# A change to a kernel

A Trainium2 kernel in Tile. Each change is traced through the code before it is run; then its result is given, and at the end why.

## The inputs

From the reference program:

~~~python
D_MODEL = 1024
BATCH = 1
SEQ = 512
DEPTH = 1
N_META = 16
ATTN_HEADS = 4
ATTN_HEAD_DIM = 64
ATTN_VALUE_DIM = 2 * ATTN_HEAD_DIM
ATTN_WIDTH = ATTN_HEADS * ATTN_VALUE_DIM
CONV_WIDTH = D_MODEL - ATTN_WIDTH
CONV_K = 3
MIX_WIDTH = ATTN_WIDTH + CONV_WIDTH
IN_PROJ_WIDTH = 3 * ATTN_WIDTH + 3 * CONV_WIDTH
N_EXPERTS = 16
EC_CAPACITY_FACTOR = 2
D_FF_EXPERT = 2 * D_MODEL
ROPE_THETA = 10000.0
Q_BLOCK = 128
NORM_EPS = 1e-6
DEPTH_2 = 2
CHUNK = 64
N_MEM = 256
N_A_LAYERS = DEPTH_2 // 2
N_B_LAYERS = DEPTH_2 - N_A_LAYERS
EPS = 1e-6
M_HEADS = 4
M_HEAD_DIM = D_MODEL // M_HEADS
M_WIDTH = M_HEADS * M_HEAD_DIM
CONV_W = 4
B_HEADS = 8
QK_NOPE = 128
QK_ROPE = 64
QK_HEAD = QK_NOPE + QK_ROPE
V_HEAD = 128
B_WIDTH = B_HEADS * V_HEAD
Q_LORA = 384
KV_LORA = 256
MEM_HEADS = 4
MEM_HEAD_DIM = 128
MEM_WIDTH = MEM_HEADS * MEM_HEAD_DIM
A_IN = 2 * M_WIDTH + 3 * M_WIDTH + 2 * M_HEADS + 2 * MEM_WIDTH
B_IN = Q_LORA + B_WIDTH + 2 * MEM_WIDTH
A_MIX = M_WIDTH + MEM_WIDTH
def setup_inputs(seed=0):
    out = dict(first_inputs(seed))
    for name, value in second_inputs(seed + 1).items():
        if name != "x":
            out[name + "_2"] = value
    return out
def setup_inputs(seed=0):
    import zlib
    import numpy as np
    out = dict(_drawn_inputs(seed))
    spreads = {}
    factors = {'lambda_q1': 8.0,
     'attn_subln_g': 4.578,
     'ffn_norm_g': 4.658,
     'a_norm_2': 6.581,
     'a_conv_b_2': 64.0,
     'a_ig_bias_2': 200.0,
     'a_h_norm_2': 8.0,
     'b_norm_2': 8.0,
     'b_q_lat_norm_2': 8.0,
     'b_q_gain_2': 8.0,
     'kv_norm_2': 8.0,
     'kv_lat_norm_2': 8.0,
     'k_gain_2': 8.0,
     'mem_norm_2': 8.0,
     'mem_q_gain_2': 8.0,
     'mem_k_gain_2': 8.0}
    for name, (base, spread) in spreads.items():
        noise = np.random.default_rng([zlib.crc32(name.encode()), seed]).standard_normal(out[name].shape)
        drawn = base * np.exp(spread * noise) if base else spread * noise
        out[name] = __import__('jax').numpy.asarray(drawn.astype(out[name].dtype))
    for name, factor in factors.items():
        out[name] = (out[name] * factor).astype(out[name].dtype)
    return out
~~~

## The kernel

This version passes the check below. Parts that the changes do not touch are left out, as marked.

~~~python
import math
from contextlib import ExitStack, nullcontext
import numpy as np
import concourse.bass as bass
import concourse.tile as tile
from concourse import mybir
F32 = mybir.dt.float32
F32R = mybir.dt.float32r
BF16 = mybir.dt.bfloat16
I32 = mybir.dt.int32
AF = mybir.ActivationFunctionType
OP = mybir.AluOpType
# ... lines 13 to 23 left out
def consts():
    p = np.arange(128)
    out = {}
    out["c_ident"] = np.eye(128, dtype=np.float32)
    inv = (10000.0 ** (-np.arange(0, 64, 2, dtype=np.float64) / 64)).astype(np.float32)
    ang = (np.arange(L, dtype=np.float32)[None, :] * inv[p % 32][:, None]).astype(np.float32)
    sgn = np.where((p // 32) % 2 == 0, -1.0, 1.0).astype(np.float32)[:, None]
    out["c_rope"] = np.stack([np.cos(ang), np.sin(ang) * sgn], 1).astype(np.float32)
    pos = np.zeros((128, 2, 5), np.float32)
    for t, (m, c0) in enumerate(XT):
        n = c0 + np.arange(m)
        pos[:m, 0, t], pos[:m, 1, t] = n // 16 * 16, n % 16
    slot = np.broadcast_to(np.arange(1, CAP + 1, dtype=np.float32), (128, CAP))
    sel = np.zeros((128, 4), np.float32)
    for h in range(4):
        sel[h::32, h] = 1.0
    ntri = np.where(p[None, :] > p[:, None], -1e30, 0.0).astype(np.float32)
    out["c_mask"] = np.concatenate([sel, ntri], 1)
    bm = np.where((p[:, None] < 64) & (p[None, :] >= 64), -1e30, 0.0)
    out["c_bmisc"] = np.concatenate([np.broadcast_to(inv, (128, 32)), bm], 1).astype(np.float32)
    out["c_iota"] = np.arange(128, dtype=np.float32)[None, :]
    out["c_misc"] = np.concatenate([pos.reshape(128, 10), slot], 1).astype(np.float32)
    return out
class Kern:
    def __init__(self, ctx, tc, A, dbg):
        self.ctx, self.tc, self.A, self.dbg = ctx, tc, A, dbg
        self.nc = tc.nc
        nc = self.nc
        self.n = 0
        self.cst = ctx.enter_context(tc.tile_pool(name="cst", bufs=1))
# ... lines 54 to 63 left out
    def load_vecs(self, pool):
# ... lines 65 to 74 left out
        for n, src in srcs.items():
            if src is None:
                continue
            k = src.shape[0] * src.shape[1] // 128
            nc.gpsimd.dma_start(rows[r:r + k], src.rearrange("a (c p) -> (a c) p", p=128))
# ... lines 80 to 82 left out
    def vecs(self, ps):
        pt = self.t(ps, [128, 512], F32, "T", 2)
        self.nc.tensor.transpose(pt[:, :128], self.vrows, self.ident)
# ... lines 86 to 93 left out
    def t(self, pool, shape, dt=F32, name=None, bufs=None):
        self.n += 1
        kw = {} if bufs is None else {"bufs": bufs}
        return pool.tile(shape, dt, name=name or f"t{self.n}", **kw)
    def stream(self, items):
        self.queue += items
    def w_dma(self):
# ... lines 101 to 103 left out
        src, shape, pool, bufs, gain = self.queue[i][:5]
        width, tag = 2048, "raw"
        if isinstance(pool, str):
            if ":" in pool:
                (pool, tag), width = pool.split(":"), 4 * L
# ... lines 109 to 120 left out
        self.nc.sync.dma_start(v, src)
        self.raws[i] = v
        return True
    def w_cv(self):
# ... lines 125 to 131 left out
        v = self.raws.pop(i)
# ... lines 133 to 137 left out
        for r in (slice(0, c), slice(c, a)):
# ... lines 139 to 143 left out
            with self.tc.issue_after(self.hold.ins) if self.hold is not None else nullcontext():
# ... lines 145 to 147 left out
                else:
                    for k in range(n):
                        self.split(hv[:, k], lv[:, k], v[:, r.start + k], gain[:, r.start + k:r.start + k + 1])
# ... lines 151 to 154 left out
    def w_get(self, ahead_cv=1, ahead_dma=4):
# ... lines 156 to 159 left out
        r = self.cvs.pop(i)
# ... lines 161 to 167 left out
    def split(self, h, l, src, gain=None):
        nc = self.nc
        if gain is None:
            nc.scalar.activation(h, src, AF.Copy)
            return nc.vector.tensor_sub(l, src, h.bitcast(F32))
        else:
            nc.scalar.activation(h, src, AF.Copy, scale=gain)
            return nc.vector.scalar_tensor_tensor(l, src, gain, h.bitcast(F32), op0=OP.mult, op1=OP.subtract)
    def mm(self, out, l, r, st, sp):
        self.last_mm = self.nc.tensor.matmul(out, l, r, start=st, stop=sp)
        if self.pin:
            self.tc.keep_in_program_order(self.last_mm)
    def tp(self, out, src, ident):
        i = self.nc.tensor.transpose(out, src, ident)
        if self.pin:
            self.tc.keep_in_program_order(i)
    def acc(self, out, terms):
        n = len(terms)
        for i, (l, r) in enumerate(terms):
            self.mm(out, l, r, i == 0, i == n - 1)
    def rsqrt(self, pool, v, name):
# ... lines 189 to 193 left out
        nc.vector.tensor_scalar(y.bitcast(I32), y.bitcast(I32), -1.0, float(0x5f3759df), op0=OP.mult, op1=OP.add)
        nc.vector.tensor_scalar_mul(v, v, -0.5)
        for _ in range(3):
            nc.vector.tensor_mul(t, y, y)
            nc.vector.tensor_mul(t, t, v)
            nc.vector.scalar_tensor_tensor(y, t, 1.5, y, op0=OP.add, op1=OP.mult)
        return y
    def rstd(self, pool, ms, n, name):
        p, k = ms.shape
        v = self.t(pool, [128, k], F32, name + "v", 2)[:p]
        self.nc.vector.tensor_scalar(v, ms, 1.0 / n, EPS, op0=OP.mult, op1=OP.add)
        return self.rsqrt(pool, v, name)
    def rsqrt_s(self, pool, v, name):
# ... lines 207 to 213 left out
        nc.vector.scalar_tensor_tensor(y, t, 1.5, y, op0=OP.add, op1=OP.mult)
        return y
    def rstd_a(self, pool, ms, n, name):
# ... lines 217 to 219 left out
        nc.scalar.activation(y, ms, AF.Ln, scale=1.0 / n, bias=self.eps[:p])
        nc.vector.tensor_scalar(v, ms, 1.0 / n, EPS, op0=OP.mult, op1=OP.add)
        nc.scalar.activation(y, y, AF.Exp, scale=-0.5)
        nc.vector.tensor_mul(t, y, y)
        nc.vector.scalar_tensor_tensor(t, t, -0.5, v, op0=OP.mult, op1=OP.mult)
        nc.vector.scalar_tensor_tensor(y, t, 1.5, y, op0=OP.add, op1=OP.mult)
        return y
class Halves:
    def __init__(self, t, n=4):
        self.t, self.n = t, n
    def __getitem__(self, ix):
        c, n = ix[1], self.n
        if isinstance(c, slice):
            h = c.start // n
            c = slice(c.start - n * h, c.stop - n * h)
# ... lines 235 to 237 left out
def chain(*gs_):
    for g in gs_:
        yield from g
# ... lines 241 to 254 left out
def block1(K):
# ... lines 256 to 258 left out
    ident = K.t(cst, [128, 128], F32, "ident")
    nc.scalar.dma_start(ident, A["c_ident"])
    K.ident = ident
    K.eps = K.t(cst, [128, 1], F32, "eps")
# ... lines 263 to 272 left out
    ps = ps_b1.__enter__()
# ... lines 274 to 284 left out
    nc.sync.dma_start(g_bc, A["mix_norm_g"].to_broadcast([128, D]))
# ... lines 286 to 295 left out
    def values(pair, w, t):
        m, c0 = XT[t]
        o = K.t(ps, [128, 512], F32, "P", 2)
        s = slice(pair * 256, pair * 256 + 256)
        if m < 128:
# ... lines 301 to 304 left out
            K.split(v_sb[0][:m, t, s], v_sb[1][:m, t, s], y)
            return
        K.acc(o[:m, :256], [(hT[a][:, k, c0:c0 + m], w[b][:, k, :]) for k in range(8) for a, b in TRIPLES])
        K.split(v_sb[0][:m, t, s], v_sb[1][:m, t, s], o[:m, :256])
# ... lines 309 to 311 left out
    for t in (0, 1, 4, 2, 3):
# ... lines 313 to 319 left out
        for hf in range(2):
            pt = K.t(ps, [128, 4, 128], F32, "T", 2)
            for c in range(4):
                cc = 4 * hf + c
                nc.tensor.transpose(pt[:, c, :m], hn[:m, cc * 128:(cc + 1) * 128], ident[:m, :m])
            cs = slice(4 * hf, 4 * hf + 4)
            K.split(hT[0][:, cs, c0:c0 + m], hT[1][:, cs, c0:c0 + m], pt[:, :, :m])
# ... lines 327 to 337 left out
    HALF = [slice(0, 264), slice(264, 528)]
# ... lines 339 to 347 left out
    def gen_qk(pair, which):
        w = K.w_get()
        for j in range(2):
            raw = K.t(p, [128, L], F32, "qraw", 2)
            sw = K.t(p, [128, L], F32, "sw", 2)
            t1 = K.t(p, [128, L], F32, "t1")
            def put(cs, o):
                nc.scalar.activation(raw[:, cs], o, AF.Copy)
                nc.vector.tensor_mul(t1[:, cs], raw[:, cs], rope[:, 0, cs])
            yield from proj_T(w, j, put)
            for b in range(4):
                nc.sync.dma_start(sw[32 * b:32 * b + 32], raw[32 * (b ^ 1):32 * (b ^ 1) + 32])
            nc.gpsimd.tensor_tensor(sw, sw, rope[:, 1], op=OP.mult)
            nc.vector.tensor_add(t1, t1, sw)
            if (which, 2 * pair + j) not in qk:
                qk[which, 2 * pair + j] = [K.t(p, [128, L], F32R, f"{which}{i}", 3) for i in range(2)]
            hl = qk[which, 2 * pair + j]
            K.split(hl[0], hl[1], t1, 0.125 if which == "q" else None)
    def gen_v(pair):
        w = K.w_get()
        for t in (0, 4, 1, 2, 3):
            values(pair, w, t)
            yield 2600
    def gen_conv(pair):
        ccs, us = [], []
        w = K.w_get()
        for j in range(2):
            c = K.t(p, [128, L], F32, "cc", 2)
            yield from proj_T(w, j, lambda cs, o: nc.scalar.activation(c[:, cs], o, AF.Copy))
            ccs.append(c)
        w = K.w_get()
        for j in range(2):
# ... lines 380 to 383 left out
            yield from proj_T(w, j, lambda cs, o: nc.vector.tensor_mul(u[:, cs.start + 1:cs.stop + 1], o, cv[:, cs]))
            wj = K.v("cw").rearrange("p (j c) -> p c j", j=3)[:, 2 * pair + j]
            nc.scalar.activation(cv, u[:, 0:L], AF.Copy, scale=wj[:, 0:1])
            nc.vector.scalar_tensor_tensor(cv, u[:, 1:L + 1], wj[:, 1:2], cv, op0=OP.mult, op1=OP.add)
            nc.vector.scalar_tensor_tensor(cv, u[:, 2:L + 2], wj[:, 2:3], cv, op0=OP.mult, op1=OP.add)
        w = K.w_get()
        for j in range(2):
            yield from proj_T(w, j, lambda cs, o: nc.vector.tensor_mul(mixed[:, 4 + 2 * pair + j, cs], o,
                                                                       ccs[j][:, cs]))
    def gen_attn(h):
# ... lines 394 to 397 left out
        def trans(a, t):
            m, c0 = XT[t]
            pt = K.t(ps, [128, 4, 128], F32, "T", 2)
            for kt in range(4):
                nc.tensor.transpose(pt[:, kt, :m], a[:m, XT[kt][1]:XT[kt][1] + 128], ident[:m, :m])
            K.split(aT[0][:, :, c0:c0 + m], aT[1][:, :, c0:c0 + m], pt[:, :, :m])
            if t == 4:
                pt = K.t(ps, [128, 4, 128], F32, "T", 2)
                nc.tensor.transpose(pt[:16, 0, :16], a[:16, 0:16], ident[:16, :16])
                K.split(aM[0][:, 0:16], aM[1][:, 0:16], pt[:16, 0, :16])
        pend = None
        for t in (4, 0, 1, 2, 3):
# ... lines 410 to 413 left out
            for i in range(2):
                r = slice(64 * i, 64 * i + 64)
                s = K.t(ps, [128, 2, 512], F32, "S", 2)
# ... lines 417 to 420 left out
                nc.scalar.activation(v2(e[:m]), s[:m, :, :264], AF.Exp, bias=mx[:m, i:i + 1], accum_out=sm[:m, i:i + 1])
# ... lines 422 to 427 left out
            nc.vector.scalar_tensor_tensor(es[0][:m], es[1][:m], rs[:m, 1:2], es[0][:m], op0=OP.mult, op1=OP.add)
# ... lines 429 to 437 left out
        for t in range(4):
            nc.tensor.transpose(pt[:16, t], am[:, t], ident)
        K.split(aM[0][:, 16:L], aM[1][:, 16:L], pt[:16].rearrange("p a b -> p (a b)"))
        yield 900
        o = K.t(ps, [128, 2, 512], F32, "S", 2)
        hs = slice(h * 128, h * 128 + 128)
# ... lines 444 to 454 left out
        for cs in HALF:
            s = K.t(ps, [128, 512], F32, "P", 2)[:, :264]
            K.mm(s, onesd, sq[:, cs], True, True)
            nc.scalar.activation(y[:, cs], s, AF.Ln, bias=K.eps)
            nc.vector.tensor_scalar_add(sq[:, cs], s, EPS)
        nc.scalar.activation(y, y, AF.Exp, scale=-0.5)
# ... lines 461 to 464 left out
        nc.vector.scalar_tensor_tensor(y, t, -3.0, y, op0=OP.add, op1=OP.mult)
        nc.vector.tensor_mul(mixed[:, h], mixed[:, h], y)
        yield 900
    run_gen(chain(gen_qk(0, "q"), gen_qk(0, "k")))
    lamv = K.t(p, [128, 4, 64], F32, "lamv")
    for i, n in enumerate(("lambda_q1", "lambda_q2", "lambda_k1", "lambda_k2")):
        nc.gpsimd.dma_start(lamv[:, i], A[n].to_broadcast([128, 64]))
# ... lines 472 to 487 left out
    K.p_pa = pa_b1
    route(K, mixed, pa)
def route(K, mixed, pa):
    nc, tc, A, ident = K.nc, K.tc, K.A, K.ident
    K.p_pm = tc.tile_pool(name="pm", bufs=1, side="right", reuse_waits="tile")
    K.pm = K.p_pm.__enter__()
    K.p_x1 = tc.tile_pool(name="ex1", bufs=1, side="right", reuse_waits="tile")
    K.pools["ex1"] = K.p_x1.__enter__()
    K.n0 = len(K.queue)
# ... lines 497 to 502 left out
    ps = ps_rt.__enter__()
    K.hn_d = nc.dram_tensor("hn_d", [L, D], F32, kind="Internal").ap()
    K.xs = [K.t(K.pm, [128, D], F32, f"x{t}") for t in range(4)]
# ... lines 506 to 509 left out
    K.iota = K.t(K.pm, [CAP, 128], F32, "iota")
# ... lines 511 to 595 left out
    K.mr_d = nc.dram_tensor("mr_d", [2, 128, 2, 512], F32, kind="Internal").ap()
    K.mk_d = nc.dram_tensor("mk_d", [2, 128, 4, 256], F32, kind="Internal").ap()
    K.mv_d = nc.dram_tensor("mv_d", [2, 128, 2, 512], F32, kind="Internal").ap()
# ... lines 599 to 608 left out
        K.hold = hi if n == 0 else None
        w = K.w_get()
        K.hold = None
# ... lines 612 to 630 left out
    K.p_pe = tc.tile_pool(name="ex", bufs=1, reuse_waits="tile")
# ... lines 632 to 639 left out
    src = affT
    nfull = (CAP - 1) // 8
    for _ in range(nfull):
        nc.vector.max(m8, src)
        nc.vector.match_replace(cur, m8, src, -1.0)
        src = cur
# ... lines 646 to 664 left out
        K.hold = nc.vector.tensor_tensor(oh[:m], misc[:m, 10:10 + CAP][:, None, :].to_broadcast([m, NE, CAP]),
                                sl[:m, t][:, :, None].to_broadcast([m, NE, CAP]), op=OP.is_equal)
# ... lines 667 to 681 left out
    xo = K.t(ps, [128, 512], F32, "R")
    xo = xo[:, :NE * 6].rearrange("p (e f) -> p e f", f=6)
    for e in range(NE):
        K.mm(xo[:CAP, e], xd[:, e], identr[:, 6 * e:6 * e + 6], True, True)
    K.idx = K.t(K.pm, [CAP, NE], I32, "idx")
    K.gate = K.t(K.pm, [CAP, NE], F32, "gate")
# ... lines 688 to 691 left out
    K.fi = K.t(K.pm, [CAP, 4, NE], F32, "fi")
    K.first = gather(K, 0)
    K.n_first = (K.n0 + K.n1, K.n0 + K.n1 + 2)
    nc.vector.tensor_add(K.gate, xs[:, :, 3], xs[:, :, 4])
    nc.vector.tensor_add(K.gate, K.gate, xs[:, :, 2])
    for t in range(4):
        nc.vector.tensor_scalar(K.fi[:, t], xs[:, :, 0], -float(NM + 128 * t), None, op0=OP.add)
# ... lines 699 to 703 left out
    mkv = [K.t(pc, [128, 2, 512], F32, n) for n in ("mk", "mv")]
    for j in range(4):
        hold, K.hold = K.hold, None if j < 2 else K.hold
        w = K.w_get(1 if j < 3 else 0, K.ring)
        K.hold = hold
        for t in range(2):
# ... lines 710 to 712 left out
            nc.scalar.activation(mkv[j // 2][:, t, j % 2 * 256:j % 2 * 256 + 256], o[:, :256], AF.Copy)
    for x, d in zip(mkv, (K.mr_d, K.mv_d)):
# ... lines 715 to 718 left out
def mem_load(K, gain, mt):
    K.nc.sync.dma_start(gain, K.A["mem_norm_2"][None, :].to_broadcast([128, D]))
    for t in range(2):
        K.nc.sync.dma_start(mt[t], K.A["mem_2"][0, 128 * t:128 * t + 128])
def mem_norm(K, p, gain, mt, ms, junk=None):
    junk = junk or K.t(p, [128, D], BF16, "junk")
    K.nc.scalar.activation(junk, mt, AF.Square, accum_out=ms)
    r = K.rstd(p, ms[:, :], D, "rs")
    K.nc.scalar.activation(mt, mt, AF.Copy, scale=r)
    K.nc.gpsimd.tensor_tensor(mt, mt, gain, op=OP.mult)
def mem_keys(K, p, l, mks):
    nc, A = K.nc, K.A
    gk = K.t(p, [128, 2, 128], F32, "mkg")
    nc.sync.dma_start(gk[:, 0], A["mem_k_gain_2"][l:l + 1].to_broadcast([128, 128]))
    nc.sync.dma_start(gk[:, 1], A["mem_q_gain_2"][l:l + 1].to_broadcast([128, 128]))
# ... lines 734 to 743 left out
    nc.gpsimd.tensor_tensor(mk, mk, r[:, :, None].to_broadcast([128, 8, 128]), op=OP.mult)
    nc.gpsimd.tensor_tensor(mk, mk, gk[:, 0:1].to_broadcast([128, 8, 128]), op=OP.mult)
    yield 0
def mem_keysT(K, p, ps, l, mk):
    nc = K.nc
    for t in range(2):
        mkT = K.t(p, [128, 4, 128], F32, "m_raw", 2)
        pt = K.t(ps, [128, 4, 128], F32, "T", 2)
        for i in range(4):
            nc.tensor.transpose(pt[:, i], mk[:, 4 * t + i], K.ident)
# ... lines 754 to 756 left out
def expert_items(K):
    A = K.A
    mkv = A["mem_w_kv_2"].rearrange("l (c p) n -> l p c n", p=128)
    mem = lambda l: [(mkv[l][:, :, 256 * j:256 * (j + 1)], (8, 256)) for j in range(4)]
# ... lines 761 to 774 left out
    K.ring = len(slots)
# ... lines 776 to 790 left out
def gather(K, e, xg=None):
    if e < K.ne:
        K.xg = K.t(K.pools["ex"], [CAP, D], F32, "xg") if xg is None else xg
        return K.nc.gpsimd.indirect_dma_start(out=K.xg, out_offset=None, in_=K.hn_d,
                                       in_offset=bass.IndirectOffsetOnAxis(ap=K.idx[:, e:e + 1], axis=0))
def experts(K):
    nc, tc, A, ident = K.nc, K.tc, K.A, K.ident
    ps_ex = tc.tile_pool(name="exps", bufs=1, space=PSUM, reuse_waits="tile")
    ps = ps_ex.__enter__()
# ... lines 800 to 804 left out
    def rows_66(src, dst):
        T = K.t(ps, [128, 2, 512], F32, "T")
        for c in range(8):
            K.tp(T[:, c // 4, (c % 4) * CAP:(c % 4 + 1) * CAP],
                                src[:, c * 128:(c + 1) * 128], ident[:CAP, :CAP])
        return K.split(dst[0], dst[1], T[:, :, :4 * CAP].rearrange("p a (c s) -> p a c s", s=CAP))
# ... lines 811 to 814 left out
    def gemm(o, x, kk, w, first, last):
        for c in range(2):
            k = kk + c
            for i, (a, b) in enumerate(TRIPLES):
                for n in range(2):
                    K.mm(o[:CAP, n], x(a, k), w[b][:, c, n * 512:(n + 1) * 512],
# ... lines 821 to 823 left out
    def sums(y, e, tags, after):
# ... lines 825 to 828 left out
        nc.vector.tensor_tensor(oh, K.iota[:, None, :].to_broadcast([CAP, 4, 128]),
                                K.fi[:, :, e:e + 1].to_broadcast([CAP, 4, 128]), op=OP.is_equal)
# ... lines 831 to 844 left out
    def mem_T(t):
        o = K.t(ps, [128, 2, 512], F32, "T")
        for c in range(8):
            K.tp(o[:, c // 4, c % 4 * 128:c % 4 * 128 + 128], K.mt[t][:, c * 128:c * 128 + 128], ident)
        if t == 0:
            K.memT = [K.t(K.pools["apre"], [128, 8, 256], F32R, f"memT{i}") for i in range(2)]
        K.split(*(x[:, :, 128 * t:128 * t + 128] for x in K.memT), o.rearrange("p a (c s) -> p (a c) s", s=128))
    xT = {}
    K.pin = True
    K.hold = gather_T(0)
    gather(K, 1)
    left = iter(())
    for e in range(K.ne):
        x = xT.pop(e)
# ... lines 859 to 901 left out
    K.pin = False
# ... lines 903 to 908 left out
        K.hold = K.last_y
# ... lines 910 to 919 left out
        K.hold = None
# ... lines 921 to 937 left out
def rows_T(K, ps, dst, src, cols):
    nc = K.nc
    for hf in range(2):
        pt = K.t(ps, [128, 4, 128], F32, "T", 2)
        for c in range(4):
            nc.tensor.transpose(pt[:, c], src[:, (4 * hf + c) * 128:(4 * hf + c + 1) * 128], K.ident)
        K.split(dst[0][:, 4 * hf:4 * hf + 4, cols], dst[1][:, 4 * hf:4 * hf + 4, cols], pt)
def mem_q(K, p, ps, w, hT, dst):
    nc, ident = K.nc, K.ident
# ... lines 947 to 949 left out
    for t in range(4):
        ts = slice(128 * t, 128 * t + 128)
# ... lines 952 to 958 left out
    nc.vector.tensor_scalar(v, ms, 128 * EPS, None, op0=OP.add)
    r = K.rsqrt(p, v, "m_rs").rearrange("p (t j) -> p t j", j=2)
    nc.vector.tensor_mul(q, q, r[:, :, :, None].to_broadcast([128, 4, 2, 128]))
    yield 0
    for j in range(2):
        o = K.t(ps, [128, 4, 128], F32, "T", 2)
        for t in range(4):
            nc.tensor.transpose(o[:, t], q[:, t, j], ident)
        d = dst(j)
        K.split(d[0], d[1], o)
# ... lines 969 to 973 left out
def mem_fetch(K, p, l, h, bufs=1, raw=("m_raw", 1)):
# ... lines 975 to 979 left out
    K.split(kv[0], kv[1], raw)
    return kv
def mem_attn(K, p, ps, kv, qT, dst, tp="m_pT"):
# ... lines 983 to 985 left out
    pT = [K.t(p, [128, 2, 512], F32R, f"{tp}{i}") for i in range(2)]
    for g in range(2):
        s = K.t(ps, [128, 2, 256], F32, "S", 2)
# ... lines 989 to 993 left out
        for t in range(2):
            nc.scalar.activation(e[:, t], s[:, t], AF.Exp, bias=st[:, 0, t:t + 1], accum_out=st[:, 1, t:t + 1])
        nc.vector.reciprocal(st[:, 2], st[:, 1])
        pt = K.t(ps, [128, 2, 2, 128], F32, "T", 2)
        for t in range(2):
            nc.scalar.activation(e[:, t], e[:, t], AF.Copy, scale=st[:, 2, t:t + 1])
            for c in range(2):
                nc.tensor.transpose(pt[:, c, t], e[:, t, 128 * c:128 * c + 128], K.ident)
        cols = slice(256 * g, 256 * g + 256)
        K.split(pT[0][:, :, cols], pT[1][:, :, cols], pt.rearrange("p c t s -> p c (t s)"))
        yield 1120
    o = K.t(ps, [128, 512], F32, "O", 1)
    K.acc(o, [(mvh[a][:, c], pT[b][:, c]) for c in range(2) for a, b in TRIPLES])
    nc.vector.scalar_tensor_tensor(dst, o, 0.5, dst, op0=OP.mult, op1=OP.mult)
    yield 1300
def silu2(K, p, dst, src):
    th = K.t(p, [128, 512], F32, "e", 3)
    K.nc.scalar.activation(th, src, AF.Tanh, scale=0.5)
    K.nc.vector.scalar_tensor_tensor(dst, th, 1.0, src, op0=OP.add, op1=OP.mult)
def softmax_T(K, p, ps, s, scale, nb):
# ... lines 1014 to 1022 left out
    nc.scalar.activation(e[:, :n], s, AF.Exp, bias=st[:, 1:2], scale=scale, accum_out=st[:, 2:3])
# ... lines 1024 to 1026 left out
    for c in range(nb):
        nc.tensor.transpose(pt[:, c], e[:, 128 * c:128 * c + 128], K.ident)
# ... lines 1029 to 1032 left out
def mm_part(K, acc, hT, k0, w, nk, first, last):
    for t in range(4):
        ts = slice(128 * t, 128 * t + 128)
        for k in range(nk):
            for i, (a, b) in enumerate(TRIPLES):
                K.mm(acc[t], hT[a][:, k0 + k, ts], w[b][:, k], first and k == 0 and i == 0,
# ... lines 1039 to 1041 left out
def out_proj(K, ps, mixed, his, rest, final):
    order = ORDER
    mh = [{}, {}]
    for c, hi in zip(order, his):
        mh[0][c], mh[1][c] = hi, rest(c)
        K.split(hi, mh[1][c], mixed(c))
    for n in range(4):
        acc = acc4(K, ps, 256)
        w = [K.w_get(0), K.w_get()]
        def part(t, cs):
            for c in cs:
                for i, (a, b) in enumerate(TRIPLES):
                    K.mm(acc[t], mh[a][c][:, 128 * t:128 * t + 128], w[c // 8][b][:, c % 8],
# ... lines 1055 to 1065 left out
def out_items(K, w):
    for n in range(4):
        ns = slice(256 * n, 256 * n + 256)
# ... lines 1069 to 1086 left out
def a_pre(K):
    nc, A, ident = K.nc, K.A, K.ident
    K.p_pre = K.tc.tile_pool(name="apre", bufs=1, side="right", reuse_waits="tile")
    p = K.pools["apre"] = K.p_pre.__enter__()
    K.ms = []
    K.gbc = K.t(p, [128, 2, D], F32, "gbc")
    nc.gpsimd.dma_start(K.gbc[:, 0], A["final_norm_g"][None, :].to_broadcast([128, D]))
    nc.gpsimd.dma_start(K.gbc[:, 1], A["a_norm_2"].to_broadcast([128, D]))
    K.gb = K.t(p, [4, 2], F32, "gb")
    nc.gpsimd.dma_start(K.gb[:, 0:1], A["a_ig_bias_2"].rearrange("a h -> h a"))
    nc.gpsimd.dma_start(K.gb[:, 1:2], A["a_fg_bias_2"].rearrange("a h -> h a"))
    w8, cs2 = K.src = K.t(p, [128, 8, 8], F32, "w8"), K.t(p, [128, 132], F32, "cs2")
    nc.gpsimd.dma_start(w8, A["a_w_in_2"][0].rearrange("(c p) n -> p c n", p=128)[:, :, 5120:5128])
    nc.gpsimd.dma_start(cs2, A["c_mask"])
    if K.fuse:
        K.mt = [K.t(p, [128, D], F32, f"mt{t}") for t in range(2)]
        K.gm = K.t(p, [128, D], F32, "gm")
        mem_load(K, K.gm, K.mt)
def a_pre2(K):
    nc, p, ident = K.nc, K.pools["apre"], K.ident
    w8, cs2 = K.src
    wif = K.t(p, [128, 8, 36], F32, "wif")
    nc.gpsimd.memset(wif, 0.0)
    nc.gpsimd.tensor_copy(wif[:, :, 0:4], w8[:, :, 0:4])
# ... lines 1111 to 1120 stand in the diff
def a_squares(K, t):
    nc, x, p = K.nc, K.xs[t], K.pools["apre"]
    K.ms.append(K.t(p, [128, 2], F32, f"ms{t}"))
    junk = K.t(p, [128, D], BF16, "junk")
    nc.scalar.activation(junk, x, AF.Square, accum_out=K.ms[t][:, 0:1])
    nc.vector.tensor_mul(x, x, K.gbc[:, 0])
    junk = K.t(p, [128, D], BF16, "junk")
    nc.scalar.activation(junk, x, AF.Square, accum_out=K.ms[t][:, 1:2])
def block2_a(K):
    nc, tc, A, ident = K.nc, K.tc, K.A, K.ident
    K.x_d = nc.dram_tensor("x_d", [4, 128, D], F32, kind="Internal").ap()
# ... lines 1132 to 1138 left out
    ps = ps_.__enter__()
# ... lines 1140 to 1142 left out
    p1 = pa_.enter_context(tc.tile_pool(name="a1", bufs=1, reuse_waits="tile"))
    hT = [K.t(p1, [128, 8, 512], F32R, f"hT{i}") for i in range(2)]
    pt_ = tc.tile_pool(name="at", bufs=1, reuse_waits="tile")
    p = pt_.__enter__()
    def values(v, w, t):
        ts = slice(128 * t, 128 * t + 128)
        o = K.t(ps, [128, 512], F32, "P", 3)
        K.acc(o[:, :256], [(hT[a][:, k, ts], w[b_][:, k]) for k in range(8) for a, b_ in TRIPLES])
        K.split(v[0][:, t, :256], v[1][:, t, :256], o[:, :256])
# ... lines 1152 to 1166 left out
    for t in range(4):
# ... lines 1168 to 1172 left out
        nc.vector.tensor_scalar(v[:, 0:1], ms[:, 0:1], 1.0 / D, EPS, op0=OP.mult, op1=OP.add)
        nc.vector.tensor_scalar(v[:, 1:2], ms[:, 1:2], 1.0 / D, None, op0=OP.mult)
        nc.vector.scalar_tensor_tensor(v[:, 1:2], v[:, 0:1], EPS, v[:, 1:2], op0=OP.mult, op1=OP.add)
# ... lines 1176 to 1178 left out
        rows_T(K, ps, hT, hn, slice(128 * t, 128 * t + 128))
        if K.fuse and t == 0:
            fill(w0, 0, 1)
        w = w or K.w_get()
        if K.fuse and t in (1, 2):
            w1 = K.w_get(0) if t == 1 else w1
            fill(w1, 1, t - 1)
        values(v0, w, t)
    for t in range(4):
        nc.gpsimd.tensor_scalar(K.xs[t], K.xs[t], rs[t][:, 0:1], None, op0=OP.mult)
        nc.sync.dma_start(K.x_d[t], K.xs[t])
    if K.fuse:
        nc.gpsimd.dma_start(K.mv_d[1], mv)
# ... lines 1192 to 1200 stand in the diff
    ig, f, t1, t2, lf = row("ig"), row("fg"), row("t1"), row("t2"), row("lf")
    nc.vector.tensor_scalar(ig, o[0:4], K.gb[:, 0:1], None, op0=OP.add)
    nc.vector.tensor_scalar(f, o[32:36], K.gb[:, 1:2], None, op0=OP.add)
    nc.vector.tensor_scalar_mul(t1, f, -1.0)
    nc.vector.tensor_tensor(t1, t1, f, op=OP.min)
    nc.scalar.activation(t1, t1, AF.Exp)
    nc.scalar.activation(t1, t1, AF.Ln, bias=1.0)
    nc.vector.scalar_tensor_tensor(lf, f, 0.0, t1, op0=OP.min, op1=OP.subtract)
    m, b = row("m"), row("b")
    nc.vector.tensor_tensor_scan(m, lf, ig, 0.0, op0=OP.add, op1=OP.max)
    nc.gpsimd.memset(t2, 1.0)
    for t in range(4):
        ts = slice(128 * t, 128 * t + 128)
        nc.vector.tensor_tensor_scan(b[:, ts], t2[:, ts], lf[:, ts], 0.0, op0=OP.mult, op1=OP.add)
# ... lines 1215 to 1218 left out
    for S in range(4):
        for T in range(S + 1, 4):
            e = b[:, 128 * T - 1:128 * T]
            if T == S + 1:
                nc.vector.tensor_copy(tot[:, S, T:T + 1], e)
            else:
                nc.vector.tensor_add(tot[:, S, T:T + 1], tot[:, S, T - 1:T], e)
    RR = K.t(p, [128, 512], F32, "RR")
    nc.gpsimd.memset(RR, 0.0)
    for S in range(4):
        d = slice(32 * S, 32 * S + 4)
        nc.vector.tensor_copy(RR[d, 128 * S:128 * S + 128], bm[:, 128 * S:128 * S + 128])
# ... lines 1231 to 1238 stand in the diff
        nc.tensor.transpose(o[:, 8 * t:8 * t + 4], ig[:, ts], ident[:4, :4])
        nc.tensor.transpose(o[:, 8 * t + 4:8 * t + 8], m[:, ts], ident[:4, :4])
    cb = K.t(p1, [128, 4, 8], F32, "cb")
    nc.vector.tensor_copy(cb, o[:, :32].rearrange("p (t x) -> p t x", x=8))
    em = K.t(p1, [128, 4, 4], F32, "em")
    nc.scalar.activation(em, cb[:, :, 4:8], AF.Exp, scale=-1.0)
    pt_.__exit__(None, None, None)
    K.p_pre.__exit__(None, None, None)
    K.p_pm.__exit__(None, None, None)
    p = pa_.enter_context(tc.tile_pool(name="a2", bufs=1, reuse_waits="tile"))
    K.p_pq = tc.tile_pool(name="aq", bufs=1, side="right", reuse_waits="tile")
    pq = K.p_pq.__enter__()
    offs = [0, 512, 896, 1152]
    qkv = {("v", 0): v0}
    def gen_v(h):
        w = K.w_get()
        v = new_v()
        for t in range(4):
            values(v, w, t)
            yield 2600
        qkv["v", h] = v
    def gen_qk(h, which):
        w = K.w_get()
        d = [K.t(pq, [128, 2, 512], F32R, f"{'qk'[which]}{i}") for i in range(2)]
        for j in range(2):
            o = proj512(K, ps, w, hT, j)
            u = K.t(p, [128, 515], F32, "u", 2)
            nc.gpsimd.memset(u[:, 0:3], 0.0)
            nc.scalar.activation(u[:, 3:515], o, AF.Copy)
            ch = which * 8 + 2 * h + j
            cw = acw[:, ch]
            cv = K.t(p, [128, 512], F32, "cv", 2)
            nc.scalar.activation(cv, u[:, 0:512], AF.Identity, scale=cw[:, 0:1], bias=acb[:, ch:ch + 1])
            for x_ in range(1, 4):
                nc.vector.scalar_tensor_tensor(cv, u[:, x_:x_ + 512], cw[:, x_:x_ + 1], cv, op0=OP.mult, op1=OP.add)
            silu2(K, p, cv, cv)
            K.split(d[0][:, j], d[1][:, j], cv)
            yield 5200
        qkv["qk"[which], h] = d
    def gen_zo(h):
        w = K.w_get()
        for j in range(2):
            silu2(K, p, mixed[2 * h + j], proj512(K, ps, w, hT, j))
            yield 5200
        w = K.w_get()
        for j in range(2):
            o = proj512(K, ps, w, hT, j)
            th = K.t(p, [128, 512], F32, "e", 3)
            nc.scalar.activation(th, o, AF.Tanh, scale=0.5)
            mx = mixed[2 * h + j]
            nc.vector.scalar_tensor_tensor(mx, th, 1.0, mx, op0=OP.add, op1=OP.mult)
            yield 5200
# ... lines 1291 to 1311 stand in the diff
        st = K.t(p, [128, 4, 3], F32, "st4")
        sq = K.t(p, [128, 256], BF16, "sq")
        for T in range(4):
            o = K.t(ps, [128, 512], F32, "O", 1)
            K.acc(o[:, :258], [(pT[a][:, offs[S] + 128 * (T - S):offs[S] + 128 * (T - S) + 128], v[b_][:, S])
                               for S in range(T + 1) for a, b_ in TRIPLES])
            x = st[:, T]
            nc.vector.tensor_scalar_mul(x[:, 0:1], o[:, 256:257], -1.0)
            nc.vector.tensor_tensor(x[:, 0:1], x[:, 0:1], o[:, 256:257], op=OP.max)
            nc.vector.tensor_tensor(x[:, 0:1], x[:, 0:1], em[:, T, h:h + 1], op=OP.max)
# ... lines 1322 to 1328 left out
            nc.vector.tensor_scalar_mul(ht[:, T], ht[:, T], r[:, T:T + 1])
        hts[h] = ht
        yield 0
    def gen_gate(h):
        ht = hts[h]
        for j in range(2):
            pt = K.t(ps, [128, 4, 128], F32, "T", 2)
            for T in range(4):
                nc.tensor.transpose(pt[:, T], ht[:, T, 128 * j:128 * j + 128], ident)
            mx = mixed[2 * h + j]
# ... lines 1339 to 1345 stand in the diff
            mq[2 * i + j] = [K.t(p, [128, 4, 128], F32R, f"mqT{x}", 2) for x in range(2)]
            return mq[2 * i + j]
        yield from mem_q(K, p, ps, w, hT, dst)
        w = K.w_get()
        for j in range(2):
            silu2(K, p, mixed[8 + 2 * i + j], proj512(K, ps, w, hT, j))
            yield 5200
    def gen_mem(h):
        if h % 2 == 0:
# ... lines 1355 to 1361 stand in the diff
    interleave((chain(gen_gate(0), mem_keys(K, p, 0, mks)), 1800), (gen_p(1), 31000))
    interleave((chain(mem_keysT(K, p, ps, 0, mks[0]), gen_attn(1)), 13000), (gen_zo(1), 21000))
    interleave((gen_gate(1), 900), (gen_memproj(0), 21000))
    interleave((chain(gen_mem(0), gen_mem(1)), 8000), (gen_p(2), 31000))
    interleave((gen_attn(2), 13000), (gen_zo(2), 21000))
    interleave((chain(gen_gate(2), mem_keys(K, p, 1, mks)), 1800), (gen_p(3), 31000))
    interleave((chain(mem_keysT(K, p, ps, 1, mks[1]), gen_attn(3)), 13000), (gen_memproj(1), 21000))
    interleave((chain(gen_mem(2), gen_gate(3), gen_mem(3)), 8800), (gen_zo(3), 24000))
    his = []
    for x in ("q0", "q1", "k0", "k1", "v0", "v1"):
# ... lines 1372 to 1376 left out
    K.px_ = tc.tile_pool(name="xres", bufs=1, reuse_waits="tile", side="right")
    K.x = x = K.t(K.px_.__enter__(), [128, 4, D], F32, "x")
# ... lines 1379 to 1383 left out
    def final(t, n, acc):
        ns = slice(256 * n, 256 * n + 256)
# ... lines 1386 to 1392 left out
def block2_b(K, out):
    nc, tc, A, ident = K.nc, K.tc, K.A, K.ident
# ... lines 1395 to 1401 left out
    ps = pl("bps", space=PSUM)
# ... lines 1403 to 1434 left out
    def mq_(i):
        keys.append(("mq", i))
# ... lines 1437 to 1452 left out
    def get(*key):
        assert keys.pop() == key, key
# ... lines 1455 to 1459 left out
    nc.scalar.dma_start(gpe[:, 0], A["b_q_gain_2"][:, 128:192].to_broadcast([128, 64]))
# ... lines 1461 to 1472 left out
    nc.scalar.dma_start(gpk[:, 0], A["k_gain_2"][None, 128:192].to_broadcast([128, 64]))
    for t in range(4):
# ... lines 1475 to 1479 left out
        rows_T(K, ps, hT, hn, slice(128 * t, 128 * t + 128))
# ... lines 1481 to 1486 left out
    nc.gpsimd.tensor_copy(maskr[:, 1], ident)
# ... lines 1488 to 1492 left out
    nc.vector.tensor_mul(ang, pf[:, :, None].to_broadcast([128, 4, 32]), cs[:, None, 0:32].to_broadcast([128, 4, 32]))
    nc.vector.tensor_scalar_mul(kk, ang, float(np.float32(1 / (2 * math.pi))))
# ... lines 1495 to 1497 left out
    for bits in (8, 11, None):
# ... lines 1499 to 1502 left out
        nc.vector.scalar_tensor_tensor(ang, kk, -c, ang, op0=OP.mult, op1=OP.add)
# ... lines 1504 to 1508 left out
    nc.vector.tensor_scalar(kk, kk, -1.0, math.pi / 2, op0=OP.mult, op1=OP.add)
    nc.scalar.activation(trig[:, 0], kk, AF.Sin)
    def rope_rows(pool, dst, src, heads):
        sh = [128, 4, heads, 32]
        cos = trig[:, 0][:, :, None, :].to_broadcast(sh)
        sin = trig[:, 1][:, :, None, :].to_broadcast(sh)
        x1, x2 = src[:, :, :, 0:32], src[:, :, :, 32:64]
        d1, d2 = dst[:, :, :, 0:32], dst[:, :, :, 32:64]
        for d, a, b, op in ((d1, cos, sin, OP.subtract), (d2, sin, cos, OP.add)):
# ... lines 1518 to 1522 left out
    nc.scalar.dma_start(lg[:, 0:256], A["kv_lat_norm_2"][None, :].to_broadcast([128, 256]))
    nc.scalar.dma_start(lg[:, 256:640], A["b_q_lat_norm_2"].to_broadcast([128, 384]))
# ... lines 1525 to 1537 left out
    def latent_T(raw, n, dst):
        for c in range(n // 128):
            o = K.t(ps, [128, 4, 128], F32, "T", 2)
            for t in range(4):
                nc.tensor.transpose(o[:, t], raw[:, t, 128 * c:128 * c + 128], ident)
            K.split(dst[0][:, c], dst[1][:, c], o.rearrange("p t s -> p (t s)"))
# ... lines 1544 to 1556 left out
    nc.gpsimd.tensor_tensor(kr, kr, gpk.to_broadcast([128, 4, 64]), op=OP.mult)
# ... lines 1558 to 1562 left out
    qkv, mq = {}, {}
    def gen_q(pr):
# ... lines 1565 to 1568 left out
        for t in range(4):
            ts = slice(128 * t, 128 * t + 128)
# ... lines 1571 to 1580 left out
        nc.gpsimd.tensor_tensor(qg, qg, gpe[:, 0][:, None, None, :].to_broadcast([128, 4, 2, 64]), op=OP.mult)
# ... lines 1582 to 1585 left out
    def gen_kv(pr):
# ... lines 1587 to 1592 left out
        for t in range(4):
            ts = slice(128 * t, 128 * t + 128)
# ... lines 1595 to 1599 left out
            K.split(v[0][:, t], v[1][:, t], o[:, :, 1])
            yield 1300
        nc.vector.tensor_add(ms, ms, pss[:, :, None].to_broadcast([128, 4, 2]))
        rk = K.rstd(p, ms.rearrange("p t x -> p (t x)"), 192, "rsk").rearrange("p (t x) -> p t x", x=2)
        kp = K.t(p, [128, 4, 2, 64], F32, "m_raw")
        nc.gpsimd.tensor_tensor(kp, kpe[:, :, None, :].to_broadcast([128, 4, 2, 64]),
                                rk[:, :, :, None].to_broadcast([128, 4, 2, 64]), op=OP.mult)
        nc.vector.tensor_mul(ks, ks, rk[:, :, :, None].to_broadcast([128, 4, 2, 128]))
        qkv["kv", pr] = ks, kp, v
        yield 0
    def gen_T(pr):
        qs, qp, rq = qkv["q", pr]
        ks, kp, v = qkv["kv", pr]
        def tr(src, name, gain):
            o = K.t(ps, [128, 4, 128], F32, "T", 2)
            for t in range(4):
                nc.tensor.transpose(o[:, t], src(t), ident)
            d = [K.t(pq, [128, 512], F32R, f"{name}{i}") for i in range(2)]
            K.split(d[0], d[1], o.rearrange("p t s -> p (t s)"), gain)
# ... lines 1619 to 1625 left out
    def gen_attn(pr):
        qT, kT, qpT, kpT, v, rq = qkv[pr]
        for hh in range(2):
            pT = [K.t(p, [128, 13, 128], F32R, f"pT{i}") for i in range(2)]
            hs = slice(64 * hh, 64 * hh + 64)
            for t in range(4):
                n = 128 * (t + 1)
                ts = slice(128 * t, n)
                s = K.t(ps, [128, 512], F32, "S", 2)
                terms = [(qT[hh][a][:, ts], kT[hh][b][:, :n]) for a, b in TRIPLES]
                terms += [(qpT[a][hs, ts], kpT[b][hs, :n]) for a, b in TRIPLES]
                for i, (l, r_) in enumerate(terms):
                    K.mm(s[:, :n], l, r_, i == 0, False)
                K.mm(s[:, ts], maskr[:, 1], maskr[:, 0], False, True)
                pt = softmax_T(K, p, ps, s[:, :n], rq[:, t, hh:hh + 1], t + 1)
                K.split(*(x[:, t:t + 3 * t + 1:3] for x in pT), pt)
                yield 600 + 400 * t
            o = K.t(ps, [128, 512], F32, "O", 1)
            for c in range(4):
                for i, (a, b) in enumerate(TRIPLES):
                    K.mm(o[:, 128 * c:], v[a][:, c, hh], pT[b][:, 4 * c:3 * c + 4],
# ... lines 1647 to 1650 left out
    def gen_mq(i):
        w = get("mq", i)
        def dst(j):
            mq[2 * i + j] = [K.t(p, [128, 4, 128], F32R, f"mqT{x}", 2) for x in range(2)]
            return mq[2 * i + j]
        yield from mem_q(K, p, ps, w, hT, dst)
    def gen_mem(h):
        kv = mem_fetch(K, p, 1, h, 1, ("e", 3))
        yield from mem_attn(K, p, ps, kv, mq[h], mixed(8 + h), tp="pT")
# ... lines 1660 to 1662 left out
    S = lambda i: chain(gen_T(i), gen_attn(i))
    run_gen(chain(gen_q(0), gen_kv(0)))
    interleave((S(0), 8000), (chain(gen_mq(0), gen_kv(1), gen_q(1)), 22500))
    interleave((chain(S(1), gen_mem(0)), 15000), (chain(Z(1, A2), gen_kv(2), gen_q(2), MZ(0, A2)), 32000))
    interleave((chain(S(2), gen_mem(1)), 9000), (chain(Z(2, A2), gen_kv(3), gen_q(3)), 21600))
# ... lines 1668 to 1680 left out
    def part(t, cs, one=False):
        nonlocal prev
        for c in cs:
            for i, (a, b) in enumerate(TRIPLES):
                beg, end = c == 0 and i == 0, c == ORDER[-1] and i == 2
                with tc.issue_after(prev.ins) if (beg or end) and t % 2 and not one else nullcontext():
                    K.mm(acc[t], mh[a][c][:, 128 * t:128 * t + 128], wo_[c // 8][b][:, c % 8],
# ... lines 1688 to 1690 left out
    def final(t, n, k):
        ns = slice(256 * n, 256 * n + 256)
# ... lines 1693 to 1695 left out
    def gen_out():
# ... lines 1697 to 1702 left out
        for i, c in enumerate(ORDER[:8]):
            mh[0][c], mh[1][c] = hi[:, i], rest(c)
            K.split(mh[0][c], mh[1][c], mixed(c))
# ... lines 1706 to 1710 left out
    interleave((chain(S(3), gen_mem(2), gen_mem(3)), 16000), (chain(gen_mq(1), Z(3, A2), MZ(1, A2), gen_out()), 42500))
    his = iter([K.t(pq, [128, 512], F32R, f"{x}{i}") for x in ("qT0", "kT0") for i in range(2)])
    rests = vbuf()
    for c in ORDER[8:]:
        mh[0][c] = next(his)
        mh[1][c] = rest(c)
        K.split(mh[0][c], mh[1][c], mixed(c))
# ... lines 1718 to 1728 left out
def emit(tc, A, dbg=None, stages=("b1",), ne=NE):
    with ExitStack() as ctx:
        if MANUAL:
            ctx.enter_context(tc.manual_schedule())
        K = Kern(ctx, tc, A, dbg or {})
        K.ne = ne
        K.r1, K.r2 = 7, 2
        K.n1 = 19
        K.fuse = "a" in stages and "ex" in stages
# ... lines 1738 to 1746 left out
        if "test2" in stages:
            K.ident = K.t(K.cst, [128, 128], F32, "ident")
            tc.nc.scalar.dma_start(K.ident, A["c_ident"])
            with tc.tile_pool(name="vps", bufs=1, space=PSUM, reuse_waits="tile") as vps:
                with tc.tile_pool(name="vrp", bufs=1, reuse_waits="tile") as vrp:
# ... lines 1752 to 1779 left out
def kernel(**inputs):
    import concourse.bacc as _bacc
    from concourse.bass_utils import run_bass_kernel_spmd as _run
    nc = _bacc.Bacc("TRN2", target_bir_lowering=False, num_devices=1)
    arrays = {n: np.ascontiguousarray(inputs[n]) for n in _INS}
    arrays.update({n: np.ascontiguousarray(a) for n, a in consts().items()})
    A = {}
    for n, a in arrays.items():
        A[n] = nc.dram_tensor(n, a.shape, mybir.dt.from_np(a.dtype), kind="ExternalInput").ap()
    A["out"] = nc.dram_tensor("out_0_dram", (512, D), F32, kind="ExternalOutput").ap()
# ... lines 1790 to 1793 left out
~~~

## The check

Each version is built for the chip and then run in the instruction-level simulator with its race detector on. The run must end, and the outputs must be finite and agree with the reference within bounds. A version can fail by a data race, a semaphore race, a deadlock, NaN or inf, wrong values, a read of memory that it has not written, or a refusal by the build. The simulator fills memory that was never written with NaN and refuses most reads of bytes that still belong to an earlier tile. Tile gives a tile its slot at its first write; tiles of one tag take their slots in the order in which the code first writes them, while other ready work may be reordered; a deadlock over slots is found when the kernel is built.

## Change 1, to the kernel above

~~~diff
--- before.py
+++ after.py
@@ -1111,10 +1111,6 @@
     nc.gpsimd.tensor_copy(wif[:, :, 32:36], w8[:, :, 4:8])
     K.wifs = [K.t(p, [128, 8, 36], F32R, f"wif{i}") for i in range(2)]
     K.split(K.wifs[0], K.wifs[1], wif)
-    K.cr = K.t(p, [128, 6, 128], F32R, "cr")
-    nc.gpsimd.tensor_copy(K.cr[:, 0:4], cs2[:, 0:4, None].to_broadcast([128, 4, 128]))
-    nc.gpsimd.tensor_copy(K.cr[:, 4], cs2[:, 4:132])
-    nc.gpsimd.tensor_copy(K.cr[:, 5], ident)
     if K.fuse:
         for t in range(2):
             mem_norm(K, p, K.gm, K.mt[t], K.t(p, [128, 1], F32, "mms", 2))
@@ -1192,9 +1188,8 @@
     hg = K.t(p1, [128, 8], F32, "hg")
     nc.vector.tensor_scalar_mul(hg, K.v("ahg"), 0.25)
     acw, acb = K.v("acw").rearrange("p (j c) -> p c j", j=4), K.v("acb")
-    cr = K.t(p1, [128, 6, 128], F32R, "cr")
-    nc.gpsimd.tensor_copy(cr, K.cr)
-    sel = cr[:, 0:4]
+    ntri = K.t(p1, [128, 128], F32, "ntri")
+    nc.gpsimd.tensor_copy(ntri, K.src[1][:, 4:132])
     o = K.t(ps, [128, 512], F32, "P", 3)
     K.acc(o[:36], [(K.wifs[a][:, k], hT[b][:, k]) for k in range(8) for a, b in TRIPLES])
     row = lambda name: K.t(p, [4, 512], F32, name)
@@ -1231,8 +1226,9 @@
         for T in range(S + 1, 4):
             ts = slice(128 * T, 128 * T + 128)
             nc.vector.tensor_scalar(RR[d, ts], bm[:, ts], tot[:, S, T:T + 1], None, op0=OP.add)
-    R2 = [K.t(p1, [128, 512], F32R, f"R{i}") for i in range(2)]
-    K.split(R2[0], R2[1], RR)
+    R_d = nc.dram_tensor("R_d", [4, 4, 512], F32, kind="Internal").ap()
+    for S in range(4):
+        nc.gpsimd.dma_start(R_d[S], RR[32 * S:32 * S + 4])
     o = K.t(ps, [128, 512], F32, "T", 2)
     for t in range(4):
         ts = slice(128 * t, 128 * t + 128)
@@ -1291,21 +1287,17 @@
     def gen_attn(h):
         q, k, v = (qkv[x, h] for x in "qkv")
         pT = [K.t(p, [128, 1280], F32R, f"pT{i}") for i in range(2)]
+        lw = lws.pop(h)
         for S in range(4):
             n = 512 - 128 * S
             ss = slice(128 * S, 128 * S + 128)
-            d = slice(32 * S, 32 * S + 4)
-            bc = K.t(ps, [128, 512], F32, "S", 2)
-            K.mm(bc[:, :n], sel[d, h], R2[0][d, 128 * S:], True, False)
-            K.mm(bc[:, :n], sel[d, h], R2[1][d, 128 * S:], False, False)
-            K.mm(bc[:, :128], cr[:, 4], cr[:, 5], False, True)
-            wt = K.t(p, [128, 512], F32, "e", 3)
-            nc.scalar.activation(wt[:, :n], bc[:, :n], AF.Exp, bias=cb[:, S, h:h + 1])
+            of = offs[S]
+            wt = lw[:, of:of + n]
+            nc.scalar.activation(wt, wt, AF.Exp, bias=cb[:, S, h:h + 1])
             s = K.t(ps, [128, 512], F32, "S", 2)
             K.acc(s[:, :n], [(k[a][:, j, ss], q[b_][:, j, 128 * S:]) for j in range(2) for a, b_ in TRIPLES])
-            nc.vector.scalar_tensor_tensor(wt[:, :n], s[:, :n], 1.0 / 64, wt[:, :n], op0=OP.mult, op1=OP.mult)
-            of = offs[S]
-            K.split(pT[0][:, of:of + n], pT[1][:, of:of + n], wt[:, :n])
+            nc.vector.scalar_tensor_tensor(wt, s[:, :n], 1.0 / 64, wt, op0=OP.mult, op1=OP.mult)
+            K.split(pT[0][:, of:of + n], pT[1][:, of:of + n], wt)
             yield 1600
         ht = K.t(p, [128, 4, 256], F32, "ht")
         ms = K.t(p, [128, 4], F32, "ms")
@@ -1339,7 +1331,13 @@
             nc.vector.scalar_tensor_tensor(mx, pt.rearrange("p t s -> p (t s)"), hg[:, 2 * h + j:2 * h + j + 1], mx,
                                            op0=OP.mult, op1=OP.mult)
             yield 440
-    mq, hts, mkv = {}, {}, {}
+    mq, hts, mkv, lws = {}, {}, {}, {}
+    def log_weights(h):
+        lw = lws[h] = K.t(p, [128, 1280], F32, "lw")
+        for S in range(4):
+            of, n = offs[S], 512 - 128 * S
+            nc.gpsimd.dma_start(lw[:, of:of + n], R_d[S, h:h + 1, 128 * S:].to_broadcast([128, n]))
+            nc.gpsimd.tensor_tensor(lw[:, of:of + 128], lw[:, of:of + 128], ntri, op=OP.add)
     def gen_memproj(i):
         w = K.w_get()
         def dst(j):
@@ -1355,7 +1353,10 @@
             for x in (h, h + 1):
                 mkv[x] = mem_fetch(K, p, 0, x, 2, ("m_raw", 2))
         yield from mem_attn(K, p, ps, mkv[h], mq[h], mixed[8 + h])
-    gen_p = lambda h: chain(gen_v(h), gen_qk(h, 1), gen_qk(h, 0))
+    def gen_p(h):
+        log_weights(h)
+        yield from chain(gen_v(h), gen_qk(h, 1), gen_qk(h, 0))
+    log_weights(0)
     run_gen(chain(gen_qk(0, 1), gen_qk(0, 0)))
     interleave((gen_attn(0), 13000), (gen_zo(0), 21000))
     mks = {}
~~~

### Trace

1. Inventory of the diff, in order.
- `a_pre2`: removes `K.cr` [128,6,128] F32R from pool `apre` and its three GpSimd copies (sel broadcast, ntri, ident).
- `block2_a` constants: removes the `a1` copy `cr` and `sel`; adds `ntri` [128,128] F32 in `a1`, copied from `K.src[1][:, 4:132]`.
- After the `RR` build: removes `R2` (two [128,512] F32R in `a1`) and its split; adds DRAM `R_d` [4,4,512] and four GpSimd DMAs from `RR[32*S:32*S+4]`.
- `gen_attn`: removes the PSUM tile `bc` (tag "S") with its three matmuls, and `wt` from tag "e"; `wt` becomes a slice of `lw`.
- New `log_weights(h)`: tile `lw` [128,1280] F32 in `a2`, four broadcast DMAs, four GpSimd adds of `ntri`.
- `gen_p` becomes a generator that first calls `log_weights(h)`; `log_weights(0)` is called before head 0.

2. Does anything printed still need `cr`, `sel`, `R2` or `K.cr`? Their printed uses are the three `bc` matmuls, all removed. `ident` in `a_pre2` is merely unused there. `K.wifs` is still built and still read by the gate matmul.

3. Are the bytes behind `ntri` live when they are read? `K.src` holds `cs2` [128,132], a tile of `apre` filled by `nc.gpsimd.dma_start(cs2, A["c_mask"])`. The copy to `a1` comes before `K.p_pre.__exit__`. Columns 0 to 3 are sel and 4 to 131 are the mask, so 4:132 gives exactly 128 columns. `a1` is entered through `pa_`, and its other tiles `cb` and `em` are likewise read later in `gen_attn`. The copy has one SBUF input and one SBUF output, legal for GpSimd.

4. `RR` to DRAM. `RR` is [128,512], zeroed by memset and then filled for d = 32S..32S+3. S=0 stores partitions 0..3, S=1 stores 32..35, S=3 stores 96..99; each is [4,512] into `R_d[S]`, also [4,512]. `RR` is allocated from `p`, which is `at` here, and `pt_.__exit__` follows. The release depends on all accessors, the DMAs among them, so later tiles on those bytes wait for the stores.

5. DRAM back to SBUF. `R_d[S, h:h+1, 128*S:]` is [1,n] with n = 512, 384, 256, 128, broadcast to 128 partitions. A queue does not order a DMA that reads what an earlier DMA on it wrote; for that pair the Trainium skill's DMA page requires a wait on the first one's completion semaphore. Both accesses name the same DRAM tensor, and Tile records read-after-write on accesses and emits the semaphores. No manual critical section surrounds these lines, so the load waits for the stores.

6. Do rows match the old selection? Old: `sel[d, h]` with `sel[h::32, h] = 1.0` picks partition 32S+h of `RR`. New: row h of `R_d[S]` is partition 32S+h. They are equal. Columns: old `128*S:` and new `128*S:` agree. For S=1, head 2: partition 34, columns 128..511, 384 values, landing in `lw[:, 512:896]`. For S=3: `lw[:, 1152:1280]`. Offsets 0, 512, 896, 1152 with n 512, 384, 256, 128 tile 1280 exactly. Every part of `lw` is written before it is read.

7. Does the single `lw` slot deadlock or overwrite? `log_weights(0)` writes it; `gen_attn(0)` reads it until its S loop ends. `log_weights(1)` runs at the first step of `gen_p(1)`, in the interleave after the one holding `gen_attn(0)`. `gen_p(2)` follows `gen_attn(1)`, and `gen_p(3)` follows `gen_attn(2)`. Readers of the old tile are issued before each new first write, so the slot frees. `lws.pop(h)` finds its key every time, since each `log_weights(h)` precedes `gen_attn(h)`.

8. Space per partition: removed from `a1` are `cr` 3072 bytes and R0/R1 2 × 2048 = 4096, total 7168. Added are `ntri` 512 and `lw` 5120, total 5632. `apre` loses 3072. No growth overall.

9. Engines in the new `gen_attn`. The Exp activation works in place on SBUF with an SBUF bias. `scalar_tensor_tensor` takes one PSUM input, `s`, and one SBUF input, `wt`, which keeps the one-PSUM-input rule. The GpSimd adds touch only SBUF. Tag "S" now has one user per trip instead of two, each trip writing then reading it, so nothing can wait in a cycle. Each `s` group starts with start=True.

10. The mask: is its orientation kept? Constant: `ntri = np.where(p[None, :] > p[:, None], -1e30, 0.0)`, so element [row r, column c] is -1e30 when c > r. Old path: `K.mm(bc[:, :128], cr[:, 4], cr[:, 5], ...)` with `cr[:, 4]` = ntri stationary and `cr[:, 5]` = identity. The Trainium skill's TensorE page gives a matmul as `lhsT.T @ rhs`, so the amount added is ntri transposed: out[r,c] = ntri[c,r] = -1e30 when r > c.

11. What are r and c? Scores are `K.acc(s[:, :n], [(k[a][:, j, ss], q[b_][:, j, 128 * S:]) ...])`: k is stationary, so partition = key within block S, column = query from 128S. Masking r > c hides keys later than the query, which is causal.

12. New path: `nc.gpsimd.tensor_tensor(lw[:, of:of + 128], lw[:, of:of + 128], ntri, op=OP.add)` adds ntri untransposed. Column 0, S=0: ntri[r,0] is 0 for every r, so query 0 sees keys 0..127, where it should see key 0 only. Column 64: rows 0..63 get -1e30, rows 64..127 stay, so the past is hidden and the future kept. Column 127: only key 127 survives. Does another line transpose it or change `c_mask`? `consts()` is untouched, the `ntri` copy is plain, and the DMA moves only R rows. The mask is reversed in all four diagonal blocks of every head.

13. Finite or not? Exp of about -1e30 gives 0. For unmasked future keys the exponent combines `bm` with `cb`, and differs from the causal one by the sum of -lf over at most 127 steps plus an ig difference. This can exceed 0 because m covers only the past. Overflow of fp32 needs about 88, i.e. mean -lf near 0.7 over the whole block. The forget bias values are not printed, so inf stays possible but is not shown. The denominator (column 256) is taken by absolute value and maximum with `em`, so division by zero does not arise.

14. Weighing. Addresses, slots, DRAM order, space and operand legality close. The swapped mask is certain on every schedule and alters every query's attention within its own block, feeding `ht`, `mixed` and the output, far beyond rounding. Overflow to inf is the lesser possibility. The forecast is finite wrong values.

Verdict before the run: it gives wrong values (chance of passing: 3 in 100).

### Result

The version produced NaN or inf.

~~~text
NonfiniteError: dt.float32@lw_15187_set:[[1280, 128], [1, 512]]_acted has 2455 nonfinite elements, 3.74603271484375%
~~~

## Trying a fix

Step 12 found it. The 2455 nonfinite elements in `lw`, [128, 512], fit S=0, n=512: unmasked future keys overflow in Exp, which step 13 left possible. The repair must supply the transposed mask; changing the constant serves all four blocks of every head.

~~~diff
--- before.py
+++ after.py
@@ -38,5 +38,5 @@
     for h in range(4):
         sel[h::32, h] = 1.0
-    ntri = np.where(p[None, :] > p[:, None], -1e30, 0.0).astype(np.float32)
+    ntri = np.where(p[None, :] < p[:, None], -1e30, 0.0).astype(np.float32)
     out["c_mask"] = np.concatenate([sel, ntri], 1)
     bm = np.where((p[:, None] < 64) & (p[None, :] >= 64), -1e30, 0.0)
~~~

Row r is the key and column c the query, so -1e30 at c < r hides later keys and Exp gives 0 there. Allocation, instruction order and DMAs stay as they were. The risks are a left-out line that also reads the mask part of `c_mask`, and a fault that the early stop hid in the `R_d` round trip or the later heads. All printed uses agree with the new orientation, so a pass is likely. Chance of passing: 88 in 100.

The patched version passed the check.

The run confirms that swapping the comparison lets the check pass, with the `R_d` round trip and the `lw` tiles in place; the patched version was not run on a chip. The patch cures the fault: the program now masks other elements. It adds no ordering and gives up no part of the change. The run does not show that no left-out line reads the mask in `c_mask`. No other printed place needs mending.

## Why change 1 failed

The deciding rule is causality in the code: with keys on rows, -1e30 must stand where row > column. An elementwise add takes the constant as it is stored. Before the change the TensorE page's `lhsT.T @ rhs` turned the stored constant round, so the old orientation was right. A chip (not run) would also attend to the future: the reversed mask follows from the code.

The trace in hindsight. Steps 10 to 12 reached the cause. The forecast failed in step 14. Step 13 rightly noted that the exponent "can exceed 0 because m covers only the past", and put the limit at a mean `-lf` near 0.7; step 14 called overflow "the lesser possibility". That assumed moderate decay without setting this limit against the gate's own scale: `lf` is `min(f, 0)` less `Ln(1 + Exp(-|f|))`, about -0.693 already at f = 0, and 127 × 0.693 is 88.0, at the edge before any negative gate value or `ig` difference. Four heads and four blocks each give pairs that could exceed it.

Step 14 also ranked by certainty alone. Exp is the first activation to take the masked data, and a nonfinite result there is met before any output comparison. The forget bias values are not printed, so the number of nonfinite elements could not be derived. The space and offset counts of steps 6 and 8 hold.

To carry over. When a mask applied by a matmul against the identity becomes an elementwise add, check for the transpose that the matmul supplied; if the mask is reversed ahead of an Exp, bound the newly open exponents over the full block before choosing between wrong values and inf.
